# A change to a kernel

A Trainium2 kernel in raw Bass. Each change is traced through the code before it is run; then its result is given, and at the end why.

## The inputs

From the reference program:

~~~python
D_MODEL = 1024
BATCH = 1
SEQ = 256
DEPTH = 2
CHUNK = 64
Q_BLOCK = 128
D_FF = 2816
EPS = 1e-6
MLA_HEADS = 8
MLA_NOPE = 64
MLA_ROPE = 32
MLA_QK = MLA_NOPE + MLA_ROPE
MLA_V = 64
Q_LORA = 256
KV_LORA = 128
ROPE_BASE = 10000.0
RWKV_HEADS = 8
RWKV_HEAD = 64
RWKV_W = RWKV_HEADS * RWKV_HEAD
DECAY_LORA = 64
A_LORA = 64
GATE_LORA = 160
GN_EPS = 64e-5
MLA_W = MLA_HEADS * MLA_V
MIX_W = MLA_W + RWKV_W
MLA_IN = Q_LORA + KV_LORA + MLA_ROPE
RWKV_SIZES = (RWKV_W, DECAY_LORA, RWKV_W, RWKV_W, A_LORA, GATE_LORA)
RWKV_IN = sum(RWKV_SIZES)
N_IN = MLA_IN + RWKV_IN
kernel_name = 'hybrid_mla_rwkv7_macaron_encoder'
f32 = jnp.float32
_drawn_inputs = setup_inputs
def setup_inputs(seed: int = 0) -> dict:
    key = jax.random.key(seed)
    ks = jax.random.split(key, 40)
    cnt = [0]
    L = DEPTH
    def nxt():
        kk = ks[cnt[0]]
        cnt[0] += 1
        return kk
    def nrm(shape, scale):
        return jax.random.normal(nxt(), shape, jnp.float32) * scale
    def gain(shape):
        return 1.0 + nrm(shape, 0.05)
    def unif(shape, lo, hi):
        return jax.random.uniform(nxt(), shape, jnp.float32, lo, hi)
    return {
        'x': nrm((BATCH, SEQ, D_MODEL), 1.0),
        'ffn1_norm': gain((L, D_MODEL)),
        'ffn1_w_gate': nrm((L, D_MODEL, D_FF), D_MODEL ** -0.5),
        'ffn1_w_up': nrm((L, D_MODEL, D_FF), D_MODEL ** -0.5),
        'ffn1_w_down': nrm((L, D_FF, D_MODEL), D_FF ** -0.5),
        'mix_norm': gain((L, D_MODEL)),
        'w_in': nrm((L, D_MODEL, N_IN), D_MODEL ** -0.5),
        'q_lat_norm': gain((L, Q_LORA)),
        'w_q_up': nrm((L, Q_LORA, MLA_HEADS * MLA_QK), Q_LORA ** -0.5),
        'kv_lat_norm': gain((L, KV_LORA)),
        'w_kv_up': nrm((L, KV_LORA, MLA_HEADS * (MLA_NOPE + MLA_V)), KV_LORA ** -0.5),
        'q_norm': gain((L, MLA_QK)),
        'k_norm': gain((L, MLA_QK)),
        'shift_mu': unif((L, RWKV_IN), 0.0, 1.0),
        'w0': unif((L, RWKV_W), -4.0, 0.0),
        'w2': nrm((L, DECAY_LORA, RWKV_W), 0.5 * DECAY_LORA ** -0.5),
        'a0': nrm((L, RWKV_W), 0.1),
        'a2': nrm((L, A_LORA, RWKV_W), A_LORA ** -0.5),
        'g2': nrm((L, GATE_LORA, RWKV_W), GATE_LORA ** -0.5),
        'k_k': 0.85 + nrm((L, RWKV_W), 0.05),
        'k_a': gain((L, RWKV_W)),
        'r_k': nrm((L, RWKV_HEADS, RWKV_HEAD), 0.1),
        'gn_gain': gain((L, RWKV_W)),
        'gn_bias': nrm((L, RWKV_W), 0.02),
        'out_norm_mla': gain((L, MLA_W)),
        'out_norm_rwkv': gain((L, RWKV_W)),
        'w_out': nrm((L, MIX_W, D_MODEL), MIX_W ** -0.5),
        'ffn2_norm': gain((L, D_MODEL)),
        'ffn2_w_gate': nrm((L, D_MODEL, D_FF), D_MODEL ** -0.5),
        'ffn2_w_up': nrm((L, D_MODEL, D_FF), D_MODEL ** -0.5),
        'ffn2_w_down': nrm((L, D_FF, D_MODEL), D_FF ** -0.5),
    }
def setup_inputs(seed=0):
    import zlib
    import numpy as np
    out = dict(_drawn_inputs(seed))
    spreads = {}
    factors = {'k_k': 2.86, 'gn_bias': 3.239, 'ffn2_norm': 2.701}
    for name, (base, spread) in spreads.items():
        noise = np.random.default_rng([zlib.crc32(name.encode()), seed]).standard_normal(out[name].shape)
        drawn = base * np.exp(spread * noise) if base else spread * noise
        out[name] = __import__('jax').numpy.asarray(drawn.astype(out[name].dtype))
    for name, factor in factors.items():
        out[name] = (out[name] * factor).astype(out[name].dtype)
    return out
~~~

## The kernel

This version passes the check below. Parts that the changes do not touch are left out, as marked.

~~~python
from contextlib import ExitStack
import numpy as np
import concourse.bass as bass
from concourse import mybir
F32 = mybir.dt.float32
F32R = mybir.dt.float32r
BF16 = mybir.dt.bfloat16
I32 = mybir.dt.int32
ALU = mybir.AluOpType
ACT = mybir.ActivationFunctionType
AX_X = mybir.AxisListType.X
P = 128
SEQ, D, DEPTH, F = 256, 1024, 2, 2816
DT, FT = D // P, F // P
H, NOPE, ROPE, DV = 8, 64, 32, 64
QK = NOPE + ROPE
QL, KVL = 256, 128
RW, HEAD, C = 512, 64, 64
NC = SEQ // C
HP = RW // P
G = NC * HP
# ... lines 22 to 29 left out
EPS, GN_EPS = 1e-6, 64e-5
DECAY = float(np.exp(-0.5))
SCALE = float(QK) ** -0.5
# ... lines 33 to 44 left out
ROW = {}
# ... lines 46 to 64 left out
    row, col = (i % C)[:, None], np.arange(C)[None, :]
# ... lines 66 to 87 left out
        self.sem, self.names, self.n = sem, names, 0
        assert len(set(names)) == len(names)
    def at(self, rnd, name):
        return rnd * len(self.names) + (self.names.index(name) + 1)
    def step(self, name):
        assert self.names[self.n % len(self.names)] == name, (name, self.names[self.n % len(self.names)])
        self.n += 1
        return 1
# ... lines 96 to 127 left out
LO, UP = slice(0, 64), slice(64, 128)
def newton(prefix):
    return [f"{prefix}_{s}" for s in ("shift", "seed") + tuple(f"{x}{i}" for i in range(3) for x in ("sq", "err", "y"))]
# ... lines 131 to 137 stand in the diff
    return [f"mask{p}", f"max{p}", f"nmax{p}"]
def pair(name):
# ... lines 140 to 174 stand in the diff
    with ExitStack() as ctx:
# ... lines 176 to 179 left out
        bank = [ctx.enter_context(nc.psum_tensor(f"bank{i}", [P, 512], F32)) for i in range(8)]
# ... lines 181 to 189 left out
        xhi = sb("xhi", [P, DT, SEQ], F32R)
        xlo = sb("xlo", [P, DT, SEQ], F32R)
# ... lines 192 to 196 left out
        root = sb("root", [P, 3, 32])
        R = sb("R", [P, SEQ])
        scaled = sb("scaled", [P, 2, SEQ])
        ymr = sb("ymr", [P, 2])
        zeros = sb("zeros", [P, 512], BF16)
        E = sb("E", [P, G, C + 1])
        stat = sb("stat", [P, 256])
# ... lines 204 to 219 left out
        rT, kT, vT, zl, ta, lc, kk, sc, einv, kmod, gT, bonus = (unit(i) for i in range(12))
        w2a2 = unit(10)[:, 0:RW]
        kf = unit(10)
# ... lines 223 to 226 left out
        b_tok, k_tok, v_tok = (tokens[:, i] for i in range(3))
        tC, pC, uC = stacks(6), stacks(7), stacks(1)
        rec = unit(3).rearrange("p (s h i) -> p s h i", s=4, h=HP)
        yT, yN, ysc = unit(6), unit(5), unit(14)
        lat = unit(14)[:, 0:768].rearrange("p (t n) -> p t n", t=3)
        lat_sq = unit(15)[:, 0:768].rearrange("p (t n) -> p t n", t=3)
        qk = soft[:].rearrange("p (s g d) -> p s g d", s=2, g=2 * H)
# ... lines 234 to 242 left out
        ymla = unit(9).rearrange("p (t n) -> p t n", t=2)
        rqs = stat[:, 40:56]
        xlat = [sb(f"xlat{i}", [P, 3, SEQ], F32R) for i in range(2)]
        scrap2 = unit(1)
# ... lines 247 to 249 left out
        def con(name):
            lo, hi = CONST[name]
            return cst[:, lo:hi]
        ident = con("ident")
        def col(name, i=0):
            return prm[:, ROW[name] + i:ROW[name] + i + 1]
# ... lines 256 to 270 left out
        mix_dve, mix_act, mix_pe = Steps(sem("mix_dve"), MIX_V), Steps(sem("mix_act"),
                                                                       MIX_A), Steps(sem("mix_pe"), MIX_P)
# ... lines 273 to 386 left out
        def _(act):
# ... lines 388 to 431 left out
            def mixing(l):
                def ahead(i):
                    name = MIX_BLOCKS[i]
                    split(mix_block(l, name), block_width(name),
                          (half_in[name], 16 * (l + 1)) if name in half_in else None)
                def mu(t):
                    i = RW_TILES.index(t) % 2
                    act.wait_ge(mix_dve.sem, mix_dve.at(l, f"pr_{t}"))
                    nc.scalar.activation(shift[:, i, 1:SEQ + 1], scaled[:, i, :], ACT.Copy,
                                         scale=col(*mu_col(t))).then_inc(mix_act.sem, mix_act.step(f"mu_{t}"))
# ... lines 442 to 475 left out
                for t in range(2):
                    ins = nc.scalar.activation(junk[:, 1, t, NOPE:QK], kpe[:, t, :], ACT.Square,
                                               accum_out=stat[:, 32 + t:33 + t])
                ins.then_inc(mix_act.sem, mix_act.step("kpsq"))
                ahead(10), mu("k2")
                act.wait_ge(mix_dve.sem, mix_dve.at(l, "lat_n"))
# ... lines 482 to 492 left out
                nc.scalar.activation(zl, zl, ACT.Identity, bias=half[:, 16:17],
                                     scale=-DECAY / 2).then_inc(mix_act.sem, mix_act.step("lw"))
                act.wait_ge(mix_dve.sem, mix_dve.at(l, "sh_k3"))
                for j in range(4):
                    ins = nc.scalar.activation(sc[:, SEQ * j:SEQ * (j + 1)], kT[:, SEQ * j:SEQ * (j + 1)], ACT.Square,
                                               scale=col("k_k", j))
                ins.then_inc(mix_act.sem, mix_act.step("kksq"))
# ... lines 500 to 507 left out
                ins.then_inc(mix_act.sem, mix_act.step("kv_e"))
                ahead(13), mu("r0")
                act.wait_ge(mix_act.sem, mix_act.at(l, "kv_e"))
# ... lines 511 to 520 left out
                act.wait_ge(mix_dve.sem, mix_dve.at(l, "lc"))
                lc_g = lc.rearrange("p (g i) -> p g i", g=G)
                nc.scalar.activation(E[:, :, 1:C + 1], lc_g, ACT.Exp).then_inc(mix_act.sem, mix_act.step("E"))
                nc.scalar.activation(einv, lc, ACT.Exp, scale=-1.0).then_inc(mix_act.sem, mix_act.step("einv"))
# ... lines 525 to 533 stand in the diff
                    ins = nc.scalar.activation(kf[:, SEQ * j:SEQ * (j + 1)], ta[:, SEQ * j:SEQ * (j + 1)], ACT.Identity,
                                               bias=half[:, 8 + j:9 + j], scale=half[:, 12 + j:13 + j])
                ins.then_inc(mix_act.sem, mix_act.step("kf"))
                ahead(19), mu("v0")
# ... lines 538 to 546 left out
                act.wait_ge(mix_dve.sem, mix_dve.at(l, "sh_g0"))
                nc.scalar.activation(lora[:, 1, :], lora[:, 1, :], ACT.Tanh, scale=0.5)
                nc.scalar.activation(lora[64:96, 2, :], lora[64:96, 2, :], ACT.Tanh,
                                     scale=0.5).then_inc(mix_act.sem, mix_act.step("gs0"))
# ... lines 551 to 556 left out
                def kept_tokens(name, dst):
                    for b in range(2):
                        act.wait_ge(mix_pe.sem, mix_pe.at(l, f"{name}_{b}"))
                        nc.scalar.activation(dst[:, 8 * b:8 * b + 8, :], bank[6 + b][:].rearrange("p (g i) -> p g i", g=8),
                                             ACT.Copy).then_inc(mix_act.sem, mix_act.step(f"{name}_{b}"))
                def kept_qk(m):
                    hq, s = m // 2, m % 2
                    for t in range(2):
                        act.wait_ge(mix_pe.sem, mix_pe.at(l, f"Q{m}_{t}"))
# ... lines 566 to 572 stand in the diff
                kept_p(2)
                kept_p(3)
                act.wait_ge(mix_dve.sem, mix_dve.at(l, "k_c"))
# ... lines 576 to 596 left out
                act.wait_ge(mix_dve.sem, mix_dve.at(l, "yc"))
                nc.scalar.activation(ysc, yT, ACT.Square).then_inc(mix_act.sem, mix_act.step("gsq"))
                kept_prob(3)
                kept_prob(4)
                kept_prob(5)
# ... lines 602 to 614 stand in the diff
                for j in range(HP):
                    nc.scalar.activation(xhi[:, 4 + j, :], yN[:, SEQ * j:SEQ * (j + 1)], ACT.Copy,
                                         scale=col("out_norm_rwkv", j)).then_inc(mix_act.sem, mix_act.step(f"yhi{4 + j}"))
                nc.scalar.activation(ysc, yN, ACT.Square).then_inc(mix_act.sem, mix_act.step("rsq"))
# ... lines 619 to 626 left out
        def _(dve):
# ... lines 628 to 634 left out
            def rsqrt(st, rnd, prefix, n, dst=None):
                v, y, t = (root[:, i, 0:n] for i in range(3))
                def did(name, ins):
                    ins.then_inc(st.sem, st.step(f"{prefix}_{name}"))
                    dve.wait_ge(st.sem, st.at(rnd, f"{prefix}_{name}"))
                did("shift", V_.tensor_scalar(t.bitcast(I32), v.bitcast(I32), 1, None, ALU.logical_shift_right))
                did("seed",
                    V_.tensor_scalar(y.bitcast(I32), t.bitcast(I32), -1.0, float(0x5F3759DF), ALU.mult,
                                     ALU.add))
                for i in range(3):
                    did(f"sq{i}", V_.tensor_tensor(t, y, y, ALU.mult))
                    did(f"err{i}", V_.scalar_tensor_tensor(t, t, -0.5, v, ALU.mult, ALU.mult))
                    did(f"y{i}", V_.scalar_tensor_tensor(dst if dst is not None and i == 2 else y, t, 1.5, y,
                                                         ALU.add, ALU.mult))
# ... lines 649 to 736 left out
            def mixing(l):
                def ahead(i):
                    split(mix_block(l, MIX_BLOCKS[i]), block_width(MIX_BLOCKS[i]))
                def tiles(v, j):
                    return v[:, SEQ * j:SEQ * (j + 1)]
# ... lines 742 to 745 left out
                def eight(v, b):
                    return v[:, 8 * b:8 * b + 8, :]
                def bank8(i):
                    return bank[i][:].rearrange("p (g i) -> p g i", g=8)
# ... lines 750 to 758 left out
                def scale(t):
                    i = RW_TILES.index(t)
                    if i >= 2:
                        dve.wait_ge(mix_dve.sem, mix_dve.at(l, f"sh_{RW_TILES[i - 2]}"))
                    dve.wait_ge(w_used, mixed(l, t))
                    V_.tensor_tensor(scaled[:, i % 2, :], bank[MIX_TILES.index(t) % 4][:, 0:SEQ], R[:],
                                     ALU.mult).then_inc(mix_dve.sem, mix_dve.step(f"pr_{t}"))
                def mixed_with_last(t):
                    i = RW_TILES.index(t)
                    dve.wait_ge(mix_act.sem, mix_act.at(l, f"mu_{t}"))
                    m = ROW[mu_col(t)[0]] + mu_col(t)[1] - ROW["mu_r"]
                    V_.scalar_tensor_tensor(dest[t], scaled[:, i % 2, :], omm[:, m:m + 1],
                                            shift[:, i % 2, 0:SEQ], ALU.mult, ALU.add).then_inc(mix_dve.sem, mix_dve.step(f"sh_{t}"))
# ... lines 772 to 807 left out
                ins.then_inc(mix_dve.sem, mix_dve.step("lat_n"))
# ... lines 809 to 813 left out
                kg, kr, km, km2 = (v.rearrange("p (t d) -> p t d", t=2) for v in (kpe_g, kpe_r, kpe_m, kpe_m2))
                V_.tensor_tensor(kg, kpe[:], qkgain[:, 1:2, :].to_broadcast((P, 2, ROPE)),
                                 ALU.mult).then_inc(mix_dve.sem, mix_dve.step("kg"))
                dve.wait_ge(mix_dve.sem, mix_dve.at(l, "kg"))
# ... lines 818 to 822 left out
                                 ALU.mult).then_inc(mix_dve.sem, mix_dve.step("kr_m"))
                dve.wait_ge(mix_dve.sem, mix_dve.at(l, "kr_m"))
                V_.tensor_tensor(kr[:, :, lo_half], km[:, :, lo_half], km2[:, :, lo_half], ALU.subtract)
                V_.tensor_tensor(kr[:, :, hi_half], km[:, :, hi_half], km2[:, :, hi_half],
                                 ALU.add).then_inc(mix_dve.sem, mix_dve.step("kr"))
                dve.wait_ge(mix_act.sem, mix_act.at(l, "lat_hi"))
# ... lines 829 to 839 stand in the diff
                    kv = bank[4 + j][:].rearrange("p (h d) -> p h d", h=4)
                    h0 = H * t + 4 * hf
# ... lines 842 to 848 stand in the diff
                dve.wait_ge(mix_dve.sem, mix_dve.at(l, "kkms"))
                rsqrt(mix_dve, l, "kk", 16)
                V_.tensor_copy(sc.rearrange("p (g i) -> p g i", g=16),
                               root[:, 1, 0:16].unsqueeze(2).to_broadcast((P, 16, 64))).then_inc(mix_dve.sem, mix_dve.step("kkw"))
# ... lines 853 to 855 left out
                for j in range(4):
                    ins = V_.scalar_tensor_tensor(tiles(kk, j), tiles(kT, j), col("k_k", j),
                                                  bank[4 + j // 2][:, SEQ * (j % 2):SEQ * (j % 2 + 1)], ALU.mult, ALU.mult)
                ins.then_inc(mix_dve.sem, mix_dve.step("kk"))
# ... lines 860 to 867 stand in the diff
                        ins = fn(c)
                    return ins
                per_chunk(lambda c: V_.scalar_tensor_tensor(grouped(AR[:, :, 0, :])[:, c], chunked(kk)[:, c],
                                                            -1.0, E_c[:, c, :, 0:C], ALU.mult,
                                                            ALU.mult)).then_inc(mix_dve.sem, mix_dve.step("a_c"))
                dve.wait_ge(mix_dve.sem, mix_dve.at(l, "kk2"))
# ... lines 874 to 884 stand in the diff
                                     ALU.mult).then_inc(mix_dve.sem, mix_dve.step(f"p1a{b}"))
                for b in range(2):
# ... lines 887 to 912 stand in the diff
                    for b in range(2):
                        dve.wait_ge(mix_pe.sem, mix_pe.at(l, f"u{k}_{b}"))
                        V_.tensor_tensor(eight(uC, b), bank8(4 + b), lev,
# ... lines 916 to 919 left out
                def kept_gram(name):
                    for b in range(2):
                        c = b + (2 if name == "gl" else 0)
                        dve.wait_ge(mix_pe.sem, mix_pe.at(l, f"{name}_{b}"))
                        V_.tensor_tensor(M2[:, 4 * c:4 * c + 4],
                                         bank[6 + b][:].rearrange("p (g s i) -> p g s i", g=4, s=2),
# ... lines 926 to 934 stand in the diff
# ... lines 935 to 942 left out
                dve.wait_ge(mix_dve.sem, mix_dve.at(l, "rqs"))
# ... lines 944 to 973 left out
                dve.wait_ge(mix_dve.sem, mix_dve.at(l, "k_c"))
# ... lines 975 to 978 left out
                dve.wait_ge(mix_act.sem, mix_act.at(l, "gs0"))
                V_.tensor_scalar(lora[:, 1, :], lora[:, 1, :], 0.5, 0.5, ALU.mult,
                                 ALU.add).then_inc(mix_dve.sem, mix_dve.step("gs0"))
# ... lines 982 to 1020 left out
                dve.wait_ge(mix_dve.sem, mix_dve.at(l, "ye1"))
                dve.wait_ge(mix_pe.sem, mix_pe.at(l, "mean"))
                for b in range(2):
                    s = slice(512 * b, 512 * (b + 1))
                    ins = V_.tensor_tensor(yT[:, s], yT[:, s], bank[4 + b][:], ALU.subtract)
# ... lines 1026 to 1031 stand in the diff
                dve.wait_ge(mix_dve.sem, mix_dve.at(l, "gv"))
# ... lines 1033 to 1059 stand in the diff
                    ins = V_.tensor_scalar(tiles(yN, j).rearrange("p (c i) -> p c i", c=NC), y_h[:, j],
                                           col("gn_gain", j), col("gn_bias", j), ALU.mult, ALU.add)
                ins.then_inc(mix_dve.sem, mix_dve.step("gg"))
                ahead(out0 + 3)
                dve.wait_ge(mix_dve.sem, mix_dve.at(l, "gg"))
                dve.wait_ge(mix_dve.sem, mix_dve.at(l, "bonus1"))
                V_.tensor_tensor(yN, yN, bonus, ALU.add).then_inc(mix_dve.sem, mix_dve.step("gb"))
                dve.wait_ge(mix_dve.sem, mix_dve.at(l, "gb"))
# ... lines 1068 to 1094 stand in the diff
                dve.wait_ge(mix_pe.sem, mix_pe.at(l, "prm1"))
# ... lines 1096 to 1103 left out
        def _(pe):
# ... lines 1105 to 1109 left out
            def turn(out, in_):
                n = in_.shape[0]
                return nc.tensor.transpose(out, in_, ident[0:n, 0:n])
# ... lines 1113 to 1139 left out
            def keep_clock(b, n):
                for _ in range(n):
                    mm(bank[b][:], zeros[:, 0:P], zeros[:], start=True, stop=True)
# ... lines 1143 to 1191 left out
            def mixing(l):
# ... lines 1193 to 1238 left out
                tile("k2")
                pe.wait_ge(small_in, l * SMALL_IN + SMALL_IN)
                pe.wait_ge(mix_act.sem, mix_act.at(l, "tanh_w"))
                pe.wait_ge(mix_dve.sem, mix_dve.at(l, "lat_n"))
# ... lines 1243 to 1250 left out
                tile("k3")
                b = blk("kvup")
                pe.wait_ge(mix_dve.sem, mix_dve.at(l, "lat_lo"))
# ... lines 1254 to 1262 left out
                tile("r0")
                pe.wait_ge(mix_act.sem, mix_act.at(l, "kv_e"))
                pe.wait_ge(mix_dve.sem, mix_dve.at(l, "kv_e"))
# ... lines 1266 to 1272 left out
                        pe.wait_ge(mix_dve.sem, mix_dve.at(l, "kkms"))
# ... lines 1274 to 1280 left out
                tile("r1")
                pe.wait_ge(mix_dve.sem, mix_dve.at(l, "kkw"))
                pe.wait_ge(mix_act.sem, mix_act.at(l, "qe1"))
                spread_heads(4).then_inc(mix_pe.sem, mix_pe.step("kkb"))
                tile("r2"), tile("r3"), tile("v0")
                pe.wait_ge(mix_dve.sem, mix_dve.at(l, "b_c"))
# ... lines 1287 to 1291 left out
                tile("v1"), tile("v2"), tile("v3")
# ... lines 1293 to 1298 left out
                tile("g0")
                eyes = con("eyes")
                for b in range(2):
                    pe.wait_ge(mix_dve.sem, mix_dve.at(l, ("pr_v3", "pr_g0")[b]))
                    for j in range(8):
                        ins = both(bank[b][:, 64 * j:64 * (j + 1)], pC[:, 8 * b + j, :], eyes, j == 0, False,
# ... lines 1305 to 1311 stand in the diff
                    for b in range(2):
                        if name in before:
                            st, what = before[name]
                            pe.wait_ge(st.sem, st.at(l, f"{what}_{b}"))
                        out = bank[6 + b]
                        if name == "br":
                            pe.wait_ge(mix_dve.sem, mix_dve.at(l, "r_c"))
                            for j in range(8):
                                ins = both(out[:, 64 * j:64 * (j + 1)], bC[:, 8 * b + j, :], AR[:, 8 * b + j, 1, :],
                                           True, True)
                        if name in ("gk", "gl"):
                            c = b + (2 if name == "gl" else 0)
                            pe.wait_ge(mix_dve.sem, mix_dve.at(l, "k_c"))
                            for h in range(HP):
                                ins = both(out[:, P * h:P * (h + 1)], kC[:, 4 * c + h, :],
                                           AR[:, 4 * c + h].rearrange("p s i -> p (s i)"), True, True)
                        if name in ("tb", "tk", "tv"):
                            if name == "tk":
                                pe.wait_ge(mix_dve.sem, mix_dve.at(l, "k_c"))
                            if name == "tv":
                                pe.wait_ge(mix_dve.sem, mix_dve.at(l, "sh_v3"))
                            for j in range(8):
                                g = 8 * b + j
                                src = {"tb": bC[:, g, :], "tk": kC[:, g, :], "tv": vT_g[:, g // HP, g % HP, :]}[name]
                                ins = both(out[:, 64 * j:64 * (j + 1)], src, eyes, True, True)
                        if name[0] == "Q":
                            hq, s = int(name[1]) // 2, int(name[1]) % 2
                            pe.wait_ge(mix_dve.sem, mix_dve.at(l, "qr"))
# ... lines 1340 to 1346 stand in the diff
                        if k == 1:
                            pe.wait_ge(mix_dve.sem, mix_dve.at(l, "p1_1"))
                        for j in range(8):
                            g = 8 * b + j
# ... lines 1351 to 1356 stand in the diff
                        pe.wait_ge(mix_dve.sem, mix_dve.at(l, f"um{k}_{b}"))
# ... lines 1358 to 1372 left out
                        pe.wait_ge(mix_act.sem, mix_act.at(l, "gT0"))
# ... lines 1374 to 1383 left out
                        pe.wait_ge(mix_act.sem, mix_act.at(l, "gT1"))
# ... lines 1385 to 1430 left out
                def turned_prob(i):
                    b, m = i // 3, i % 3
                    if i == 1:
                        pe.wait_ge(mix_dve.sem, mix_dve.at(l, "bonus0"))
# ... lines 1435 to 1442 stand in the diff
                def attended(h):
                    b, j = h // 4, h % 4
                    if j == 0:
# ... lines 1446 to 1460 stand in the diff
                    ins = mm(bank[4 + b][:], con("meanbd"), yT[:, 512 * b:512 * (b + 1)], start=True, stop=True)
                ins.then_inc(mix_pe.sem, mix_pe.step("mean"))
# ... lines 1463 to 1468 stand in the diff
                for j in range(8):
# ... lines 1470 to 1490 stand in the diff
                                    wlo[:, b.slot, s], k % 4 == 0, k % 4 == 3, skip_group_check=True)
# ... lines 1492 to 1498 left out
                pe.wait_ge(mix_dve.sem, mix_dve.at(l, "gy"))
# ... lines 1500 to 1506 left out
                ins.then_inc(mix_pe.sem, mix_pe.step("rms"))
# ... lines 1508 to 1542 left out
~~~

## The check

Each version is built for the chip and then run in the instruction-level simulator with its race detector on. The run must end, and the outputs must be finite and agree with the reference within bounds. A version can fail by a data race, a semaphore race, a deadlock, NaN or inf, wrong values, a read of memory that it has not written, or a refusal by the build. The simulator fills memory that was never written with NaN and refuses most reads of bytes that still belong to an earlier tile. The race detector takes semaphore waits and drains, with what follows from them, as order. Queue order serves between TensorE's matmuls and transposes, except in the row-tile case below; on another engine it does not order a compute instruction's write after an earlier compute instruction's read, whatever the distance. It also counts as data races, when nothing orders them, two engines on one PSUM bank and 32-partition quadrant, reads included; two matmuls from different row tiles of one tiling mode into one bank and quadrant; and two Pool instructions in which different Q7 cores both read or both write the same 16 partitions, the cores being counted from each operand's start partition. A wait on an engine's compute instruction covers its earlier compute instructions. Most reads of SBUF or PSUM bytes last written under another tensor's name are refused, padding included.

## Change 1, to the kernel above

~~~diff
--- before.py
+++ after.py
@@ -131,7 +131,7 @@
 NORM_V = [f"lo{i}" for i in range(4)] + ["ms"] + newton("norm") + ["row"]
 NORM_A = [f"hi{i}" for i in range(4)] + ["sq"]
 LV = range(1, LEVELS + 1)
-FILLS = {0: ("tb",), 1: ("tv", "br"), 2: ("tk", "gk"), 3: ("gl",), 4: ("Q0", "Q1"), 5: ("Q2", "Q3")}
+FILLS = {1: ("tv", "br"), 2: ("tk", "gk"), 3: ("gl",), 4: ("Q0", "Q1"), 5: ("Q2", "Q3")}
 def tile_steps(t, *more):
     return [f"pr_{t}", f"sh_{t}"] + list(more)
 def max_steps(p):
@@ -140,35 +140,34 @@
     return [f"{name}_{b}" for b in range(2)]
 MIX_V = (["prm1", "prm", "omm", "half_wa", "one_k", "half_k", "qkcol"] + NORM_V
          + ["pr_q0", "pr_q1", "pr_kv"] + tile_steps("gp") + tile_steps("wa", "lat_ms", *newton("lat")) + tile_steps("k0")
-         + tile_steps("k1", "lat_n") + tile_steps("k2", "kg", "kr_m", "kr", "lat_lo") + tile_steps("k3", "lc", "kv_e")
-         + tile_steps("r0", "kkms", *newton("kk"), "kkw") + tile_steps("r1", "kk", "kk2") + tile_steps("r2", "a_c", "b_c")
-         + tile_steps("r3") + tile_steps("v0", "kmod") + tile_steps("v1", "p1a0", "p1a1", "p1_0", "p1_1")
-         + tile_steps("v2", "kss", "qkms", *newton("qk"), "rqs") + tile_steps("v3", "r_c") + tile_steps("g0")
-         + ["t0_0", "t0_1"]
-         + pair("um1") + pair("tb") + ["k_c", "tc1_0"] + pair("br") + ["tc1_1"]
+         + tile_steps("k1", "lat_n") + tile_steps("k2", "kg", "kr_m", "kr", "lat_lo") + tile_steps("k3", "kv_e")
+         + tile_steps("r0", "lc", "kkms", *newton("kk"), "kkw") + tile_steps("r1", "kk", "kk2", "a_c", "b_c") + tile_steps("r2")
+         + tile_steps("r3") + tile_steps("v0", "p1a0", "p1a1", "p1_0", "p1_1") + tile_steps("v1")
+         + tile_steps("v2", "kmod") + tile_steps("v3", "r_c") + ["pr_g0", "t0_0", "t0_1", "sh_g0"]
+         + pair("um1") + ["kss", "qkms"] + newton("qk") + ["rqs", "k_c", "tc1_0"] + pair("br") + ["tc1_1"]
          + pair("um2") + ["kn", "kx", "tc2_0"] + pair("gk") + ["tc2_1", "qg"]
          + pair("um3") + pair("gl") + ["qr_m"] + pair("tc3") + ["qr"]
          + pair("um4") + ["rk", "gs0", "gs1"] + pair("tc4") + pair("um5")
          + ["x0", "u0", "s0"] + max_steps(0) + ["x1", "u1", "sa1", "s1"] + max_steps(1)
          + ["ye0", "x2", "bonus0", "bonus1", "u2"] + max_steps(2) + ["sa2", "s2", "x3", "u3"] + max_steps(3)
-         + ["ye1", "pT1", "pT2", "yc", "rinv", "gv"] + newton("gv") + ["gvw", "o", "ylo0", "ylo1", "gy", "gg", "gb", "gm", "yms"] + newton("ym")
-         + [f"ylo{4 + j}" for j in range(HP)]
+         + ["ye1", "pT1", "pT2", "yc", "rinv", "o0", "gv"] + newton("gv") + ["gvw", "o1", "ylo0", "ylo1", "gy", "ylo2", "ylo3", "gg", "gb", "gm"]
+         + [f"ylo{4 + j}" for j in range(HP)] + ["yss", "yms"] + newton("ym")
          + [f"resm{i}" for i in range(4)] + ["rms"] + newton("rms"))
 MIX_A = (NORM_A + ["lat_sq", "mu_gp", "mu_wa", "tanh_w", "mu_k0", "mu_k1", "kpe", "kpsq", "mu_k2", "lat_hi", "tz", "ta",
-                   "mu_k3", "lw", "kksq", "kv_e", "mu_r0", "ksq0", "qe0", "qe1", "E", "einv", "mu_r1", "ksq", "mu_r2",
-                   "qsq0", "mu_r3", "kf", "mu_v0", "m1_0", "m1_1", "qsq", "mu_v1", "mu_v2", "mu_v3", "mu_g0", "gs0"]
-         + pair("tv") + pair("pc1") + pair("tk") + pair("pc2") + pair("pc3")
+                   "mu_k3", "lw", "kksq", "kv_e", "mu_r0", "ksq0", "qe0", "qe1", "E", "einv", "mu_r1", "ksq", "qsq0",
+                   "mu_r2", "mu_r3", "kf", "mu_v0", "m1_0", "m1_1", "qsq", "mu_v1", "mu_v2", "mu_v3", "mu_g0", "gs0"]
+         + pair("tb") + pair("tv") + pair("pc1") + pair("tk") + pair("pc2") + pair("pc3")
          + pair("Q0") + pair("Q1") + pair("pc4") + pair("Q2") + pair("Q3") + pair("pc5")
-         + ["gT0", "ex0", "gT1", "ex1", "ex2", "pT0", "ex3", "gsq", "pT3", "pT4", "pT5", "yhi0", "yhi1", "ysq"]
+         + ["gT0", "ex0", "gT1", "ex1", "ex2", "pT0", "ex3", "gsq", "pT3", "pT4", "pT5", "yhi0", "yhi1", "ysq0", "yhi2", "yhi3", "ysq"]
          + [f"yhi{4 + j}" for j in range(HP)] + ["rsq"])
 MIX_P = (["prm1", "prm", "rb", "latss", "latb", "peT", "z", "a", "kkss", "kkb", "gb0", "gb1", "tp0", "tp1", "ti0", "ti1"]
-         + pair("tb")
          + [x for k in LV for x in [f"u{k}_0", f"u{k}_1"]
+            + (pair("tb") if k == 1 else [])
             + [y for b in range(2) for y in (pair(FILLS[k][b]) if b < len(FILLS[k]) else [])
                + ([f"t{k}_{b}"] if k < LEVELS else []) + [f"p{k}_{b}"]]]
          + ["x0", "sc0", "u0", "gup_0", "s0", "y0", "gup_1", "x1", "sc1", "u1", "s1", "y1", "bsum_0", "bsum_1", "x2", "u2", "sc2",
-            "s2", "y2", "x3", "u3", "sc3", "y3", "pT0", "pT1", "pT2", "mean", "pT3", "pT4", "pT5", "var", "pv",
-            "gvb", "yT0", "yT1", "rms", "sum0", "sum1", "sum2"])
+            "s2", "y2", "x3", "u3", "sc3", "y3", "pT0", "pT1", "pT2", "mean", "pv0", "pT3", "pT4", "pT5", "var",
+            "yT0", "pv1", "gvb", "yT1", "rms", "sum0", "sum1", "sum2"])
 def mu_col(tile):
     return {"wa": ("mu_wa", 0), "g0": ("mu_g", 0), "gp": ("mu_g2", 0)}.get(tile) or (f"mu_{tile[0]}", int(tile[1]))
 def build(nc, x, par, w, consts, out):
@@ -525,9 +524,10 @@
                 ahead(16), mu("r1")
                 act.wait_ge(mix_dve.sem, mix_dve.at(l, "kv_e"))
                 squares("ksq", 1, H, 2 * H, True)
-                ahead(17), mu("r2")
+                ahead(17)
                 act.wait_ge(mix_act.sem, mix_act.at(l, "qe1"))
                 squares("qsq0", 0, 0, H, True)
+                mu("r2")
                 ahead(18), mu("r3")
                 act.wait_ge(mix_act.sem, mix_act.at(l, "ta"))
                 for j in range(4):
@@ -566,7 +566,8 @@
                         nc.scalar.activation(qkT[s][hq][0:QK, :, P * t:P * (t + 1)],
                                              bank[6 + t][0:QK, :].rearrange("p (h n) -> p h n", h=4), ACT.Copy,
                                              scale=qkcol[0:QK, s:s + 1]).then_inc(mix_act.sem, mix_act.step(f"Q{m}_{t}"))
-                act.wait_ge(mix_dve.sem, mix_dve.at(l, "rqs"))
+                act.wait_ge(mix_act.sem, mix_act.at(l, "qsq"))
+                kept_tokens("tb", b_tok)
                 kept_tokens("tv", v_tok)
                 kept_p(1)
                 kept_tokens("tk", k_tok)
@@ -602,13 +603,13 @@
                 for i in range(2):
                     act.wait_ge(mix_pe.sem, mix_pe.at(l, f"yT{i}"))
                     for f in (2 * i, 2 * i + 1):
-                        ins = nc.scalar.activation(xhi[:, f, :], bank[2 + i][:, SEQ * (f % 2):SEQ * (f % 2 + 1)],
-                                                   ACT.Copy, scale=col("out_norm_mla", f))
-                    ins.then_inc(mix_act.sem, mix_act.step(f"yhi{i}"))
-                for t in range(2):
-                    ins = nc.scalar.activation(scrap2[:, 512 * t:512 * (t + 1)], ymla[:, t, :], ACT.Square,
-                                               accum_out=stat[:, 160 + t:161 + t])
-                ins.then_inc(mix_act.sem, mix_act.step("ysq"))
+                        nc.scalar.activation(xhi[:, f, :], bank[(2, 3, 6, 7)[f]][:, 0:SEQ],
+                                             ACT.Copy, scale=col("out_norm_mla", f)).then_inc(mix_act.sem, mix_act.step(f"yhi{f}"))
+                    for t in range(2):
+                        ins = nc.scalar.activation(scrap2[:, 512 * t + SEQ * i:512 * t + SEQ * (i + 1)],
+                                                   ymla[:, t, SEQ * i:SEQ * (i + 1)], ACT.Square,
+                                                   accum_out=stat[:, 160 + 2 * i + t:161 + 2 * i + t])
+                    ins.then_inc(mix_act.sem, mix_act.step("ysq" if i else "ysq0"))
                 out0 = MIX_BLOCKS.index("out0")
                 ahead(out0 + 3), ahead(out0 + 4), ahead(out0 + 5)
                 act.wait_ge(mix_dve.sem, mix_dve.at(l, "gm"))
@@ -829,11 +830,6 @@
                 V_.tensor_tensor(xlat[1][:], lat, xlat[0][:].bitcast(F32),
                                  ALU.subtract).then_inc(mix_dve.sem, mix_dve.step("lat_lo"))
                 scale("k3"), ahead(11), mixed_with_last("k3")
-                dve.wait_ge(mix_act.sem, mix_act.at(l, "lw"))
-                for j in range(4):
-                    ins = V_.tensor_tensor_scan(tiles(lc, j), con("reset"), tiles(zl, j), 0.0, ALU.mult, ALU.add)
-                ins.then_inc(mix_dve.sem, mix_dve.step("lc"))
-                ahead(12)
                 dve.wait_ge(w_used, mixed(l, "kvup"))
                 for j in (2, 3):
                     t, hf = j // 2, j % 2
@@ -842,7 +838,12 @@
                     V_.tensor_copy(qk[:, 1, h0:h0 + 4, 0:NOPE], kv[:, :, 0:NOPE])
                     ins = V_.tensor_copy(V[:, t, 4 * hf:4 * hf + 4, :], kv[:, :, NOPE:])
                 ins.then_inc(mix_dve.sem, mix_dve.step("kv_e"))
+                ahead(12)
                 scale("r0"), ahead(13), mixed_with_last("r0")
+                dve.wait_ge(mix_act.sem, mix_act.at(l, "lw"))
+                for j in range(4):
+                    ins = V_.tensor_tensor_scan(tiles(lc, j), con("reset"), tiles(zl, j), 0.0, ALU.mult, ALU.add)
+                ins.then_inc(mix_dve.sem, mix_dve.step("lc"))
                 dve.wait_ge(mix_pe.sem, mix_pe.at(l, "kkss"))
                 V_.tensor_scalar(root[:, 0, 0:16], bank[7][:, 0:16], 1e-24, None,
                                  ALU.max).then_inc(mix_dve.sem, mix_dve.step("kkms"))
@@ -860,8 +861,6 @@
                 dve.wait_ge(mix_dve.sem, mix_dve.at(l, "kk"))
                 dve.wait_ge(mix_act.sem, mix_act.at(l, "einv"))
                 V_.scalar_tensor_tensor(lc, ta, 1.0, kk, ALU.add, ALU.mult).then_inc(mix_dve.sem, mix_dve.step("kk2"))
-                scale("r2"), ahead(17), mixed_with_last("r2")
-                dve.wait_ge(mix_act.sem, mix_act.at(l, "einv"))
                 E_c = E[:].rearrange("p (h c) i -> p c h i", h=HP)
                 def per_chunk(fn):
                     for c in range(NC):
@@ -874,11 +873,9 @@
                 per_chunk(lambda c: V_.scalar_tensor_tensor(grouped(bC)[:, c], chunked(lc)[:, c], 0.5,
                                                             chunked(einv)[:, c], ALU.mult,
                                                             ALU.mult)).then_inc(mix_dve.sem, mix_dve.step("b_c"))
+                scale("r2"), ahead(17), mixed_with_last("r2")
                 scale("r3"), ahead(18), mixed_with_last("r3")
                 scale("v0"), ahead(19), mixed_with_last("v0")
-                dve.wait_ge(mix_act.sem, mix_act.at(l, "kf"))
-                V_.tensor_tensor(kmod, kT, kf, ALU.mult).then_inc(mix_dve.sem, mix_dve.step("kmod"))
-                scale("v1"), ahead(20), mixed_with_last("v1")
                 for b in range(2):
                     dve.wait_ge(mix_act.sem, mix_act.at(l, f"m1_{b}"))
                     V_.tensor_tensor(eight(pC, b), bank8(4 + b), con("level1T").unsqueeze(1).to_broadcast((P, 8, C)),
@@ -887,26 +884,19 @@
                     dve.wait_ge(mix_dve.sem, mix_dve.at(l, f"p1a{b}"))
                     V_.tensor_tensor(eight(pC, b), eight(pC, b), con("eyes").unsqueeze(1).to_broadcast((P, 8, C)),
                                      ALU.add).then_inc(mix_dve.sem, mix_dve.step(f"p1_{b}"))
+                scale("v1"), ahead(20), mixed_with_last("v1")
                 scale("v2"), ahead(21), mixed_with_last("v2")
-                dve.wait_ge(mix_act.sem, mix_act.at(l, "qsq"))
-                V_.tensor_tensor(stat[:, 16:32].rearrange("p (t h) -> p t h", t=2),
-                                 stat[:, 16:32].rearrange("p (t h) -> p t h", t=2),
-                                 stat[:, 32:34].unsqueeze(2).to_broadcast((P, 2, H)),
-                                 ALU.add).then_inc(mix_dve.sem, mix_dve.step("kss"))
-                dve.wait_ge(mix_dve.sem, mix_dve.at(l, "kss"))
-                V_.tensor_scalar(root[:, 0, :], stat[:, 0:32], 1.0 / QK, EPS, ALU.mult,
-                                 ALU.add).then_inc(mix_dve.sem, mix_dve.step("qkms"))
-                dve.wait_ge(mix_dve.sem, mix_dve.at(l, "qkms"))
-                rsqrt(mix_dve, l, "qk", 32)
-                V_.tensor_scalar(rqs, root[:, 1, 0:16], SCALE, None, ALU.mult).then_inc(mix_dve.sem, mix_dve.step("rqs"))
+                dve.wait_ge(mix_act.sem, mix_act.at(l, "kf"))
+                V_.tensor_tensor(kmod, kT, kf, ALU.mult).then_inc(mix_dve.sem, mix_dve.step("kmod"))
                 scale("v3"), ahead(22), mixed_with_last("v3")
                 per_chunk(lambda c: V_.tensor_tensor(grouped(AR[:, :, 1, :])[:, c], chunked(rT)[:, c],
                                                      E_c[:, c, :, 1:C + 1],
                                                      ALU.mult)).then_inc(mix_dve.sem, mix_dve.step("r_c"))
-                scale("g0"), ahead(23), mixed_with_last("g0")
+                scale("g0")
                 for b in range(2):
                     dve.wait_ge(mix_pe.sem, mix_pe.at(l, f"ti{b}"))
                     V_.tensor_copy(eight(tC, b), bank8(b)).then_inc(mix_dve.sem, mix_dve.step(f"t0_{b}"))
+                ahead(23), mixed_with_last("g0")
                 upper = con("upper").rearrange("p (s i) -> p s i", s=2)
                 def masked_u(k):
                     lev = con("level")[:, 64 * (k - 1):64 * k].unsqueeze(1).to_broadcast((P, 8, C))
@@ -926,9 +916,17 @@
                                          upper.unsqueeze(1).to_broadcast((P, 4, 2, C)),
                                          ALU.mult).then_inc(mix_dve.sem, mix_dve.step(f"{name}_{b}"))
                 masked_u(1)
-                for b in range(2):
-                    dve.wait_ge(mix_pe.sem, mix_pe.at(l, f"tb_{b}"))
-                    V_.tensor_copy(eight(b_tok, b), bank8(6 + b)).then_inc(mix_dve.sem, mix_dve.step(f"tb_{b}"))
+                dve.wait_ge(mix_act.sem, mix_act.at(l, "qsq"))
+                V_.tensor_tensor(stat[:, 16:32].rearrange("p (t h) -> p t h", t=2),
+                                 stat[:, 16:32].rearrange("p (t h) -> p t h", t=2),
+                                 stat[:, 32:34].unsqueeze(2).to_broadcast((P, 2, H)),
+                                 ALU.add).then_inc(mix_dve.sem, mix_dve.step("kss"))
+                dve.wait_ge(mix_dve.sem, mix_dve.at(l, "kss"))
+                V_.tensor_scalar(root[:, 0, :], stat[:, 0:32], 1.0 / QK, EPS, ALU.mult,
+                                 ALU.add).then_inc(mix_dve.sem, mix_dve.step("qkms"))
+                dve.wait_ge(mix_dve.sem, mix_dve.at(l, "qkms"))
+                rsqrt(mix_dve, l, "qk", 32)
+                V_.tensor_scalar(rqs, root[:, 1, 0:16], SCALE, None, ALU.mult).then_inc(mix_dve.sem, mix_dve.step("rqs"))
                 dve.wait_ge(mix_dve.sem, mix_dve.at(l, "kmod"))
                 per_chunk(lambda c: V_.tensor_tensor(grouped(kC)[:, c], chunked(kmod)[:, c],
                                                      chunked(einv)[:, c], ALU.mult)).then_inc(mix_dve.sem, mix_dve.step("k_c"))
@@ -1026,6 +1024,18 @@
                 ins.then_inc(mix_dve.sem, mix_dve.step("yc"))
                 dve.wait_ge(mix_act.sem, mix_act.at(l, "ex3"))
                 V_.reciprocal(stat[:, 144:160], stat[:, 128:144]).then_inc(mix_dve.sem, mix_dve.step("rinv"))
+                dve.wait_ge(mix_dve.sem, mix_dve.at(l, "rinv"))
+                rinv = stat[:, 144:160].rearrange("p (b t j) -> p b t j", b=4, t=2)
+                def normalised(i):
+                    dve.wait_ge(mix_pe.sem, mix_pe.at(l, f"pv{i}"))
+                    for t in range(2):
+                        s = slice(SEQ * i, SEQ * (i + 1))
+                        ins = V_.tensor_tensor(ymla[:, t, s].rearrange("p (b j d) -> p b j d", b=2, j=2),
+                                               bank[t][:, s].rearrange("p (b j d) -> p b j d", b=2, j=2),
+                                               rinv[:, 2 * i:2 * i + 2, t, :].unsqueeze(3).to_broadcast((P, 2, 2, DV)),
+                                               ALU.mult)
+                    ins.then_inc(mix_dve.sem, mix_dve.step(f"o{i}"))
+                normalised(0)
                 dve.wait_ge(mix_pe.sem, mix_pe.at(l, "var"))
                 V_.tensor_scalar(root[:, 0, 0:16], bank[4][:, 0:16], GN_EPS, None,
                                  ALU.add).then_inc(mix_dve.sem, mix_dve.step("gv"))
@@ -1033,27 +1043,20 @@
                 rsqrt(mix_dve, l, "gv", 16)
                 V_.tensor_copy(sc.rearrange("p (g i) -> p g i", g=16),
                                root[:, 1, 0:16].unsqueeze(2).to_broadcast((P, 16, 64))).then_inc(mix_dve.sem, mix_dve.step("gvw"))
-                dve.wait_ge(mix_dve.sem, mix_dve.at(l, "rinv"))
-                dve.wait_ge(mix_pe.sem, mix_pe.at(l, "pv"))
-                rinv = stat[:, 144:160].rearrange("p (b t j) -> p b t j", b=4, t=2)
-                for t in range(2):
-                    ins = V_.tensor_tensor(ymla[:, t, :].rearrange("p (b j d) -> p b j d", b=4, j=2),
-                                           bank[t][:].rearrange("p (b j d) -> p b j d", b=4, j=2),
-                                           rinv[:, :, t, :].unsqueeze(3).to_broadcast((P, 4, 2, DV)), ALU.mult)
-                ins.then_inc(mix_dve.sem, mix_dve.step("o"))
+                normalised(1)
                 out0 = MIX_BLOCKS.index("out0")
-                for i in range(2):
-                    dve.wait_ge(mix_act.sem, mix_act.at(l, f"yhi{i}"))
-                    for f in (2 * i, 2 * i + 1):
-                        ins = V_.scalar_tensor_tensor(xlo[:, f, :], bank[2 + i][:, SEQ * (f % 2):SEQ * (f % 2 + 1)],
-                                                      col("out_norm_mla", f), xhi[:, f, :].bitcast(F32), ALU.mult,
-                                                      ALU.subtract)
-                    ins.then_inc(mix_dve.sem, mix_dve.step(f"ylo{i}"))
+                def low_part(f):
+                    dve.wait_ge(mix_act.sem, mix_act.at(l, f"yhi{f}"))
+                    V_.scalar_tensor_tensor(xlo[:, f, :], bank[(2, 3, 6, 7)[f]][:, 0:SEQ],
+                                            col("out_norm_mla", f), xhi[:, f, :].bitcast(F32), ALU.mult,
+                                            ALU.subtract).then_inc(mix_dve.sem, mix_dve.step(f"ylo{f}"))
+                low_part(0), low_part(1)
                 dve.wait_ge(mix_pe.sem, mix_pe.at(l, "gvb"))
                 for b in range(2):
                     s = slice(512 * b, 512 * (b + 1))
                     ins = V_.tensor_tensor(yT[:, s], yT[:, s], bank[4 + b][:], ALU.mult)
                 ins.then_inc(mix_dve.sem, mix_dve.step("gy"))
+                low_part(2), low_part(3)
                 dve.wait_ge(mix_dve.sem, mix_dve.at(l, "gy"))
                 y_h = yT.rearrange("p (c h i) -> p h c i", c=NC, h=HP)
                 for j in range(HP):
@@ -1068,27 +1071,30 @@
                 dve.wait_ge(mix_act.sem, mix_act.at(l, "gT1"))
                 V_.tensor_tensor(yN, yN, gT, ALU.mult).then_inc(mix_dve.sem, mix_dve.step("gm"))
                 ahead(out0 + 4)
-                dve.wait_ge(mix_act.sem, mix_act.at(l, "ysq"))
-                V_.tensor_scalar(root[:, 0, 0:2], stat[:, 160:162], 1.0 / (H * DV), EPS, ALU.mult,
-                                 ALU.add).then_inc(mix_dve.sem, mix_dve.step("yms"))
-                dve.wait_ge(mix_dve.sem, mix_dve.at(l, "yms"))
-                rsqrt(mix_dve, l, "ym", 2, ymr[:])
                 for j in range(HP):
                     dve.wait_ge(mix_act.sem, mix_act.at(l, f"yhi{4 + j}"))
                     V_.scalar_tensor_tensor(xlo[:, 4 + j, :], tiles(yN, j), col("out_norm_rwkv", j),
                                             xhi[:, 4 + j, :].bitcast(F32), ALU.mult,
                                             ALU.subtract).then_inc(mix_dve.sem, mix_dve.step(f"ylo{4 + j}"))
                 ahead(out0 + 5)
+                dve.wait_ge(mix_act.sem, mix_act.at(l, "ysq"))
+                V_.tensor_tensor(root[:, 2, 0:2], stat[:, 160:162], stat[:, 162:164],
+                                 ALU.add).then_inc(mix_dve.sem, mix_dve.step("yss"))
+                dve.wait_ge(mix_dve.sem, mix_dve.at(l, "yss"))
+                V_.tensor_scalar(root[:, 0, 0:2], root[:, 2, 0:2], 1.0 / (H * DV), EPS, ALU.mult,
+                                 ALU.add).then_inc(mix_dve.sem, mix_dve.step("yms"))
+                dve.wait_ge(mix_dve.sem, mix_dve.at(l, "yms"))
+                rsqrt(mix_dve, l, "ym", 2, ymr[:])
                 dve.wait_ge(w_used, mixed(l, "out3"))
                 for i in range(4):
                     V_.scalar_tensor_tensor(x_quarter(i), bank[i][:], ymr[:, i % 2:i % 2 + 1], x_quarter(i), ALU.mult,
                                             ALU.add).then_inc(mix_dve.sem, mix_dve.step(f"resm{i}"))
+                ahead(out0 + 6)
                 dve.wait_ge(mix_pe.sem, mix_pe.at(l, "rms"))
                 V_.tensor_scalar(root[:, 0, 0:2], bank[0][:, 0:2], 1.0 / RW, EPS, ALU.mult,
                                  ALU.add).then_inc(mix_dve.sem, mix_dve.step("rms"))
                 dve.wait_ge(mix_dve.sem, mix_dve.at(l, "rms"))
                 rsqrt(mix_dve, l, "rms", 2)
-                ahead(out0 + 6)
                 ahead(out0 + 7)
             dve.wait_ge(const_in, 16)
             for l in range(DEPTH):
@@ -1305,7 +1311,7 @@
                                    skip_group_check=True)
                     ins.then_inc(mix_pe.sem, mix_pe.step(f"ti{b}"))
                 vT_g = vT.rearrange("p (h c i) -> p c h i", h=HP, c=NC)
-                before = {"tv": (mix_dve, "tb"), "br": (mix_act, "tv"), "tk": (mix_dve, "br"), "gk": (mix_act, "tk"),
+                before = {"tv": (mix_act, "tb"), "br": (mix_act, "tv"), "tk": (mix_dve, "br"), "gk": (mix_act, "tk"),
                           "gl": (mix_dve, "gk"), "Q0": (mix_dve, "gl"), "Q1": (mix_act, "Q0"), "Q2": (mix_act, "Q1"),
                           "Q3": (mix_act, "Q2")}
                 def fill(name):
@@ -1340,7 +1346,6 @@
                             for j in range(4):
                                 ins = turn(out[0:QK, P * j:P * (j + 1)], qk[:, s, H * b + 4 * hq + j, :])
                         ins.then_inc(mix_pe.sem, mix_pe.step(f"{name}_{b}"))
-                fill("tb")
                 for k in LV:
                     for b in range(2):
                         pe.wait_ge(mix_dve.sem, mix_dve.at(l, f"t0_{b}" if k == 1 else f"tc{k - 1}_{b}"))
@@ -1351,6 +1356,8 @@
                             ins = both(bank[4 + b][:, 64 * j:64 * (j + 1)], M1[:, g, 0, :], tC[:, g, :], True, True)
                         ins.then_inc(mix_pe.sem, mix_pe.step(f"u{k}_{b}"))
                     last = k == LEVELS
+                    if k == 1:
+                        fill("tb")
                     for b in range(2):
                         if b < len(FILLS[k]):
                             fill(FILLS[k][b])
@@ -1435,8 +1442,8 @@
                     if i > 1:
                         st = mix_dve if i in (3, 4) else mix_act
                         pe.wait_ge(st.sem, st.at(l, f"pT{i - 2}"))
-                    if i % 3 == 0:
-                        pe.wait_ge(mix_act.sem, mix_act.at(l, f"ex{2 * b + 1}"))
+                    if i == 0:
+                        pe.wait_ge(mix_act.sem, mix_act.at(l, "ex1"))
                     for j in range(4):
                         ins = turn(bank[6 + i % 2][:, P * j:P * (j + 1)], prob[:, 4 * b + j, P * m:P * (m + 1)])
                     ins.then_inc(mix_pe.sem, mix_pe.step(f"pT{i}"))
@@ -1446,15 +1453,22 @@
                         st = mix_act if b else mix_dve
                         pe.wait_ge(st.sem, st.at(l, f"pT{3 * b + 2}"))
                         if b:
-                            pe.wait_ge(st.sem, st.at(l, "pT4"))
+                            pe.wait_ge(mix_dve.sem, mix_dve.at(l, "o0"))
                         else:
                             pe.wait_ge(mix_act.sem, mix_act.at(l, "pT0"))
                     s, n = slice(DV * h, DV * (h + 1)), slice(P * j, P * (j + 1))
                     mm(bank[0][:, s], probT[3 * b][:, n], V[:, 0, h, :], start=True, stop=True)
                     mm(bank[1][:, s], probT[3 * b + 1][:, n], V[:, 0, h, :], start=True, stop=False)
                     ins = mm(bank[1][:, s], probT[3 * b + 2][:, n], V[:, 1, h, :], start=False, stop=True)
-                    if h == H - 1:
-                        ins.then_inc(mix_pe.sem, mix_pe.step("pv"))
+                    if j == 3:
+                        ins.then_inc(mix_pe.sem, mix_pe.step(f"pv{b}"))
+                def turned_out(i):
+                    pe.wait_ge(mix_dve.sem, mix_dve.at(l, f"o{i}"))
+                    for f in (2 * i, 2 * i + 1):
+                        for t in range(2):
+                            ins = turn(bank[(2, 3, 6, 7)[f]][:, P * t:P * (t + 1)],
+                                       ymla[:, t, P * f:P * (f + 1)])
+                    ins.then_inc(mix_pe.sem, mix_pe.step(f"yT{i}"))
                 turned_prob(0), turned_prob(1), turned_prob(2)
                 pe.wait_ge(mix_dve.sem, mix_dve.at(l, "ye1"))
                 for b in range(2):
@@ -1463,6 +1477,8 @@
                 keep_clock(0, 4)
                 for h in range(4):
                     attended(h)
+                pe.wait_ge(mix_act.sem, mix_act.at(l, "ex3"))
+                keep_clock(2, 4)
                 for i in range(3, 6):
                     turned_prob(i)
                 pe.wait_ge(mix_act.sem, mix_act.at(l, "gsq"))
@@ -1470,21 +1486,16 @@
                     ins = mm(bank[4][:, 2 * j:2 * j + 2], ysc[:, P * j:P * (j + 1)], con("meanbd")[:, 0:P:64],
                              start=True, stop=True)
                 ins.then_inc(mix_pe.sem, mix_pe.step("var"))
-                keep_clock(2, 4)
+                turned_out(0)
+                keep_clock(5, 3)
                 for h in range(4, 8):
                     attended(h)
                 pe.wait_ge(mix_dve.sem, mix_dve.at(l, "gvw"))
                 spread_heads(4).then_inc(mix_pe.sem, mix_pe.step("gvb"))
-                pe.wait_ge(mix_dve.sem, mix_dve.at(l, "o"))
-                for i in range(2):
-                    for f in (2 * i, 2 * i + 1):
-                        for t in range(2):
-                            ins = turn(bank[2 + i][:, SEQ * (f % 2) + P * t:SEQ * (f % 2) + P * (t + 1)],
-                                       ymla[:, t, P * f:P * (f + 1)])
-                    ins.then_inc(mix_pe.sem, mix_pe.step(f"yT{i}"))
+                turned_out(1)
                 def output(k):
                     b = blk(f"out{k}")
-                    pe.wait_ge(mix_dve.sem, mix_dve.at(l, "ylo1" if k < 4 else f"ylo{k}"))
+                    pe.wait_ge(mix_dve.sem, mix_dve.at(l, f"ylo{k}"))
                     for q in range(4):
                         n, s = slice(P * (q % 2), P * (q % 2 + 1)), slice(512 * (q // 2), 512 * (q // 2 + 1))
                         ins = three(bank[4 * (k // 4) + q][:], xhi[:, k, n], xlo[:, k, n], whi[:, b.slot, s],
~~~

### Trace

1. The diff, in order.
 - `FILLS`, `MIX_V`, `MIX_A`, `MIX_P`: "tb" leaves level 0 and moves to ACT; "pv", "o" and "yT" split in halves; steps "o0", "o1", "ylo2", "ylo3", "yss", "ysq0", "yhi2", "yhi3" appear.
 - ACT: `qsq0` goes ahead of `mu("r2")`; the wait on "rqs" becomes one on "qsq"; b_tok is copied here; yhi is per f from banks 2, 3, 6, 7; ysq is two halves into stat 160:164.
 - DVE: `lc`, `a_c`, `b_c`, `kmod`, the qk statistics, t0 and `ahead(12)` move; b_tok copies go; `normalised`, `low_part` and "yss" appear; the ym rsqrt moves down and `ahead(out0 + 6)` up.
 - PE: `before["tv"]`, the place of `fill("tb")`, prob waits, "pv{b}", `turned_out`, keep_clock banks 2 and 5, and the wait in `output`.

2. Do the counters match the calls? DVE runs kv_e, pr_r0, sh_r0, lc, kkms, newton, kkw, pr_r1, sh_r1, kk, kk2, a_c, b_c, r2, r3, v0, p1a0, p1a1, p1_0, p1_1, v1, v2, kmod, v3, r_c, pr_g0, t0_0, t0_1, sh_g0, um1, kss. The list reads the same. The tail runs rinv, o0, gv, newton, gvw, o1, ylo0, ylo1, gy, ylo2, ylo3, gg, gb, gm, ylo4..7, yss, yms, newton, resm; this matches. PE runs mean, pv0, pT3..5, var, yT0, pv1, gvb, yT1, as listed. ACT runs yhi0, yhi1, ysq0, yhi2, yhi3, ysq, as listed.

3. Can the lc move cycle? ACT E waits for lc; lc waits for lw, which ACT issues before mu_r0. DVE reaches lc after sh_r0, needing mu_r0, issued before E. PE's wait on kkms needs lc first, whose inputs do not depend on that PE wait. No cycle.

4. a_c and b_c now precede r2. a_c has waits on "kk" and "einv" (which covers E), and b_c has the wait on "kk2". Where AR and bC lie is left out, so an alias is not judged.

5. kmod reads kT (unit 1), and um1 writes uC (also unit 1). Does anything order that write after the read? um1_b waits for PE u1_b, PE u1_b waits for t0_b, and t0_b follows kmod on DVE. The chain closes it. kf in unit 10 waits for act "kf" and stays until gT0, much later.

6. b_tok on ACT: the copy waits for PE tb_b in banks 6 and 7. `fill("tv")` waits for act tb_0 and tb_1 before overwriting those banks, and so later PE readers of b_tok follow the copies. ACT's wait on "rqs" is gone, but rqs writes stat 40:56, not tokens. Its other effect, covering qsq, is replaced by `at(l, "qsq")`. PE Q fills still wait for "qr".

7. The kss block now follows um1, with its "qsq" wait moved along. root[:, 1] is overwritten by the seed after kkw read it; PE waited for kkw, made kkb, and DVE's kk work used kkb's result, so the order exists. t0 before sh_g0: PE's ti1 needs pr_g0, issued before t0_0, so neither side hangs.

8. Attention output. `attended(0)` to `attended(3)` write columns 0:256 of banks 0 and 1, pv0 increments, DVE o0 reads them. `attended(4)` waits for "o0" and for act pT5, which covers ACT's pT3 and pT4. No PE write enters bank 0 or 1 between. `keep_clock(2, 4)` follows ex3; `keep_clock(5, 3)` follows gsq, hence yc, which read bank 5. Both close.

9. Transposes: `turned_out(0)` writes bank 2 (f=0) and bank 3 (f=1) after o0. `turned_out(1)` writes banks 6 and 7 after o1, with pT4 and pT5 already awaited. ysq0 reads ymla columns 0:256 while o1 writes 256:512; these are disjoint. stat 160:164 is four columns, written by i=0 (160, 161) and i=1 (162, 163), summed in yss after "ysq". The operand of yss is root[:, 2], and a wait on yss precedes yms.

10. The relaxed output wait. Before, blocks 0 to 3 waited for "ylo1". Now the line is `pe.wait_ge(mix_dve.sem, mix_dve.at(l, f"ylo{k}"))`. For k=0 that is ylo0. The loop then writes `bank[4 * (k // 4) + q]`: q=0 to 3 gives banks 0, 1, 2, 3, with start at k=0.
 - Bank 0 and 1: the last DVE read is o1, which precedes ylo0. Ordered.
 - Bank 2: low_part(0) reads it and is ylo0 itself; it waited for yhi0, ACT's read. Ordered.
 - Bank 3: `low_part(1)` reads `bank[(2, 3, 6, 7)[1]]`, bank 3, and increments ylo1, one count after ylo0. ACT's yhi1 also reads bank 3. Does anything hold output(0)'s q=3 matmul behind them?

11. Candidates for that order. PE's waits just before are gvw (earlier than o1), then o1 in `turned_out(1)`, then ylo0. DVE's ylo0 waited for yhi0 only, so yhi1 is not covered either. `blk("out0")` comes before the wait; the weight splits of out3 to out5 on DVE stand after gy and gg, so out0's split belongs to an earlier place. The lines after `output` are left out, up to the wait on "gy"; that wait follows in program order and, even so, protects only what comes after it. If output(0) stood after it, ylo1 would be covered; but gy is what frees banks 4 and 5, which blocks 4 to 7 write, and a per-k wait on ylo0 and ylo1 would then be idle. The printed design has out0 issued first. Queue order on DVE says nothing about PE's start.

12. Would the detector count it? The Trainium skill's PSUM page says a TensorE write and a VectorE or ScalarE access on one bank and quadrant at once collide, and that the guard goes by bank and quadrant, not by address. Bank 3, all four quadrants, has PE writes unordered with DVE's ylo1 read and ACT's yhi1 read. Beyond the collision, the matmul overwrites the transposed values of f=1 that ylo1 still needs.

13. Blocks further on: output(4) waits for ylo4, later than ylo3 and its yhi3, so banks 6 and 7 close. The moved `ahead(out0 + 6)` follows the wait on out3's use. resm waits for ymr's producer through the rsqrt waits.

14. Weighing: counters match and no cycle appears. The forecast is a data race in PSUM bank 3, where output(0) waits for ylo0 while ylo1 and yhi1 still read. The remaining doubt is the unprinted place of the output(0) call.

Verdict before the run: it fails with a data race (chance of passing: 12 in 100).

### Result

The version failed with a data race.

~~~text
PsumBankConflict: PSUM bank conflict (core 0): PE WRITE(bank3) and the earlier DVE READ(bank3) both use PSUM bank 3, partitions 0-31, and nothing orders them: the earlier instruction is DVE instruction #478 and engine PE is only synchronized with DVE instructions through #477.
Prior Instruction I-2427 : DVE TensorScalarPtr wait:S[mix_act]>=79 out=[dt.float32r@xlo_set+256:[[2048, 128], [1, 256]]] in=[dt.float32@bank3_set:[[512, 128], [1, 256]], dt.float32@prm_set+71:[[80, 128], [1, 1]], dt.float32@xhi_set+256:[[2048, 128], [1, 256]]] op0=AluOpType.mult reverse0=False op1=AluOpType.subtract reverse1=False apply_transpose=False is_tensor_scalar_addr=False is_scalar_tensor_tensor=True is_tensor_tensor_scan=False negate_second_output=False  update:S[mix_dve]++1
Current Instruction I-5758 :  PE Matmult out=[dt.float32@bank3_set:[[512, 128], [1, 512]]] in=[dt.float32r@whi_set+512:[[3072, 128], [1, 512]], dt.float32r@xhi_set+128:[[2048, 128], [1, 128]]] start_tensor_calc=True stop_tensor_calc=False tile_size=(128, 128) tile_position=(0, 0) 
~~~

## Trying a fix

Steps 10 and 11 found it. `S[mix_act]>=79` is "yhi1", so DVE #478 is "ylo1", reading bank 3. PE I-5758 is `output(0)` at q=3, covered only through #477, "ylo0". Block 0 must wait for "ylo1"; blocks 2 and 3 keep their own waits.

~~~diff
--- before.py
+++ after.py
@@ -1496,5 +1496,5 @@
                 def output(k):
                     b = blk(f"out{k}")
-                    pe.wait_ge(mix_dve.sem, mix_dve.at(l, f"ylo{k}"))
+                    pe.wait_ge(mix_dve.sem, mix_dve.at(l, f"ylo{max(k, 1)}"))
                     for q in range(4):
                         n, s = slice(P * (q % 2), P * (q % 2 + 1)), slice(512 * (q // 2), 512 * (q // 2 + 1))
~~~

Block 0 now starts after DVE's reads of banks 2 and 3; "ylo1" itself waits for "yhi1", which covers ACT's reads. Banks 6 and 7 stay guarded by "ylo4". No counter changes, and "ylo1" needs only "yT0" from PE, so no cycle arises. The remaining risk is a fault after I-5758 that the stop hid, for example around `ahead(out0 + 6)`. Chance of passing: 86 in 100.

The patched version passed the check.

The run confirms that "ylo1" was the missing guard. The patch cures the fault, though no chip ran the patched version. It gives up the start of block 0's matmuls into banks 0 to 2 at "ylo0"; blocks 2 and 3 keep their own waits.

The try's "needs only "yT0" from PE" is false: "ylo1" follows `normalised(1)` on DVE, which waits for "pv1". That also precedes `output(0)`, so no cycle arises.

## Why change 1 failed

The waits before a matmul have to cover other engines' earlier accesses to the bank and quadrants that it writes, not only the block's own input. The rule of one engine per bank and quadrant comes from the check and the Trainium skill's PSUM page. Before the change, the shared wait for "ylo1" protected every bank that block 0 writes.

By that page, a chip whose accesses overlap raises `PSUM_COLLISION`, and colliding readers mostly get wrong data.

The trace in hindsight. The forecast was right. Step 10 decided it with "ylo1, one count after ylo0". Step 12 named the bank and both readers; the message names only DVE's read, and ACT's "yhi1" read is likely unordered as well.

Step 1 is false in listing "yT" among the steps "split in halves": `MIX_P` already held "yT0" and "yT1", and the change moves "yT0" ahead of "pv1".

Step 11 rested on left-out lines for where `output(0)` is called and what `blk` waits for, and argued from the design. The result settles both: neither orders the matmul after DVE's read. Step 5 took `stacks(1)` to be unit 1 from a definition that is not printed.

To carry over. When a wait before a matmul group is narrowed from a shared step to one per block, list every PSUM bank and quadrant that the blocks write. For the first block that writes each one, check that its new step, or an earlier wait on PE, covers the last access there by DVE and by ACT.
